# A change to a kernel

A Trainium2 kernel in raw Bass. Each change is traced through the code before it is run; then its result is given, and at the end why.

## The inputs

From the reference program:

~~~python
D_MODEL = 1024
BATCH = 1
SEQ = 256
DEPTH = 2
HEAD_DIM = 64
S5_WIDTH = D_MODEL // 4
S5_GROUP = 16
S5_GROUPS = S5_WIDTH // S5_GROUP
S5_STATE = 64
MOBA_WIDTH = 3 * D_MODEL // 8
MOBA_HEADS = MOBA_WIDTH // HEAD_DIM
GDN_WIDTH = 3 * D_MODEL // 8
GDN_HEADS = GDN_WIDTH // HEAD_DIM
MIX_WIDTH = S5_WIDTH + MOBA_WIDTH + GDN_WIDTH
IN_SIZES = (S5_WIDTH, MOBA_WIDTH, MOBA_WIDTH, MOBA_WIDTH,
            GDN_WIDTH, GDN_WIDTH, GDN_WIDTH, GDN_WIDTH, GDN_HEADS, GDN_HEADS)
IN_COLS = sum(IN_SIZES)
MOBA_BLOCK = 256
MOBA_TOPK = 3
MOBA_QBLOCK = 32
GDN_CHUNK = 64
CONV_WIDTH = 4
D_FF = 7 * D_MODEL // 2
N_EXPERTS = 8
TOP_K = 2
N_DENSE = (DEPTH + 1) // 2
N_MOE = DEPTH // 2
DEEPNORM_ALPHA = (2 * DEPTH) ** 0.25
DEEPNORM_BETA = (8 * DEPTH) ** -0.25
LN_EPS = 1e-5
RMS_EPS = 1e-6
kernel_name = "hymba_s5_moba_gdn_deepnorm_moe"
F32 = jnp.float32
~~~

The reference program's inputs, by name, type and shape:

~~~text
x: float32 [1, 256, 1024]
w_in: float32 [2, 1024, 2956]
w_out: float32 [2, 1024, 1024]
s5_lam_re: float32 [2, 16, 64]
s5_lam_im: float32 [2, 16, 64]
s5_log_dt: float32 [2, 16]
s5_b_re: float32 [2, 16, 64, 16]
s5_b_im: float32 [2, 16, 64, 16]
s5_c_re: float32 [2, 16, 16, 64]
s5_c_im: float32 [2, 16, 16, 64]
s5_d: float32 [2, 16, 16]
s5_glu_w: float32 [2, 256, 256]
s5_glu_b: float32 [2, 256]
gdn_conv_w: float32 [2, 4, 1152]
gdn_a_log: float32 [2, 6]
gdn_dt_bias: float32 [2, 6]
gdn_norm_w: float32 [2, 64]
ln1_g: float32 [2, 1024]
ln1_b: float32 [2, 1024]
ln2_g: float32 [2, 1024]
ln2_b: float32 [2, 1024]
ffn_w_gate: float32 [1, 1024, 3584]
ffn_w_up: float32 [1, 1024, 3584]
ffn_w_down: float32 [1, 3584, 1024]
moe_router: float32 [1, 1024, 8]
moe_w_gate: float32 [1, 8, 1024, 3584]
moe_w_up: float32 [1, 8, 1024, 3584]
moe_w_down: float32 [1, 8, 3584, 1024]
~~~

## The kernel

This version passes the check below. Parts that the changes do not touch are left out, as marked.

~~~python
from contextlib import ExitStack
import numpy as np
import concourse.bass as bass
from concourse import mybir
ALU = mybir.AluOpType
ACT = mybir.ActivationFunctionType
F32 = mybir.dt.float32
F32R = mybir.dt.float32r
I32 = mybir.dt.int32
U32 = mybir.dt.uint32
AX_X = mybir.AxisListType.X
P = 128
D = 1024
T = 256
L = 2
NB = T // P
KT = D // P
S5W, MBW, GDW = 256, 384, 384
HD = 64
NH = 6
# ... lines 21 to 23 left out
FF = 3584
FC = FF // 512
NE = 8
# ... lines 27 to 34 left out
WIN = [(0, 512), (512, 512), (1024, 384), (1408, 512), (1920, 512), (2432, 524)]
SLOT = KT * 524
SLOTS = 4
PIECE = 2048
RAWS, PARTS = 7, 3
TOKENS_AT = 16
SEQ = [(w, 0, p) for w in "GU" for p in range(2)]
# ... lines 42 to 45 left out
NP = len(SEQ)
OPENING = SEQ[0:4]
# ... lines 48 to 90 left out
A_XT, A_SLOTS = 0, KT * T
# ... lines 92 to 94 left out
ARENA = A_PHASE + 2 * ST * T
A_RAW = A_SLOTS
A_XS = A_RAW + RAWS * PIECE
A_HI = A_XS + 2 * D * NB
A_LO = A_HI + PARTS * PIECE
A_HT = A_LO + PARTS * PIECE
A_SG = A_HT + 4096
A_H = A_SG + 1024
# ... lines 103 to 112 left out
def build(nc, x_in, w_in, w_out, consts, params, s5_b, glu_w, ln, wg, wu, wd, mg, mu, md, zeros, xg_rows, y_rows, out):
    ctx = ExitStack()
    with ctx:
# ... lines 116 to 118 left out
        def sem(name):
            sems[name] = ctx.enter_context(nc.semaphore(name))
            return sems[name]
        arena = sb("arena", ARENA)
# ... lines 123 to 126 left out
        xT = arena[:, A_XT:A_XT + KT * T].rearrange("p (k t) -> p k t", k=KT)
        cst = sb("cst", CW)
        par = sb("par", PW)
        score_rows = sb("score_rows", NH * 3 * P)
# ... lines 131 to 136 left out
        rt = sb("rt", 160)
        ps = ctx.enter_context(nc.psum_tensor("ps", [P, 8, 512], F32))
        def C(name, rows=slice(0, P)):
            return cst[rows, CO[name]:CO[name] + (CH if name in _halves else P)]
# ... lines 141 to 184 left out
        S = zf(O_ST, 384).rearrange("p (j e) -> p j e", j=3)
        osq = up
        raw = [arena[:, A_RAW + PIECE * i:A_RAW + PIECE * (i + 1)] for i in range(RAWS)]
        hi = [parts(f"hi{i}", A_HI + PIECE * i, PIECE) for i in range(PARTS)]
        lo = [parts(f"lo{i}", A_LO + PIECE * i, PIECE) for i in range(PARTS)]
        xs = [parts(f"xs{i}", A_XS + NB * D * i, NB * D) for i in range(2)]
        xs_x = [t[:, :].rearrange("p (k t) -> p k t", k=KT) for t in xs]
# ... lines 192 to 198 stand in the diff
        hh = arena[:, A_H:A_H + 1024]
        def sm(a, n):
            return small[:, a:a + n]
        ab = sm(0, 24).rearrange("p (b c) -> p b c", b=2)
        xx, l1, beta, g_i, gsum = sm(24, 12), sm(36, 12), sm(48, 12), sm(60, 12), sm(72, 48)
# ... lines 204 to 214 left out
        hi_ready, lo_ready, piece_used = sem("hi_ready"), sem("lo_ready"), sem("piece_used")
# ... lines 216 to 221 left out
        x_ready, xt_psum, xt_act, xt_dve = (sem(n) for n in ("x_ready", "xt_psum", "xt_act", "xt_dve"))
# ... lines 223 to 254 left out
        xs_hi, xs_lo = sem("xs_hi"), sem("xs_lo")
        gate_silu, h_ready, ht_psum, ht_hi, ht_lo, down_part = (
            sem(n) for n in ("gate_silu", "h_ready", "ht_psum", "ht_hi", "ht_lo", "down_part"))
        lg_psum, gate_exp_in, gate_exp, sel_ready, pos_psum, route_ready = (
            sem(n) for n in ("lg_psum", "gate_exp_in", "gate_exp", "sel_ready", "pos_psum", "route_ready"))
        xg_zeroed, rows_ready, x_scattered, x_scaled, xg_loaded = (
# ... lines 261 to 273 stand in the diff
        class Order:
            def __init__(self, eng, s):
                self.eng, self.s, self.n = eng, s, 0
            def __call__(self, ins):
# ... lines 278 to 282 left out
            def then(self, ins):
                self(ins)
                self.wait()
# ... lines 286 to 290 left out
        def piece(wg_, wu_, wd_, r):
            w, j, p = SEQ[r] if isinstance(r, int) else r
            if w == "D":
# ... lines 294 to 296 left out
        def tiles_of(t, w):
            return t[:, 0:PIECE].rearrange("p (k n) -> p k n", k=2 if w == "D" else 4)
        def turned_in(j):
            return 2 if j % FC == 0 else j % 2
# ... lines 301 to 306 left out
        def _(sp):
            def load_mixer(l):
                for c in range(8):
                    if c >= SLOTS:
                        sp.wait_ge(proj_psum, 13 * l + (2, 4, 6, 8)[c - SLOTS])
                    elif l and c < 3:
                        sp.wait_ge(lo_ready, (NP - 4, NP - 2, NP)[c])
                    elif l:
                        sp.wait_ge(piece_used, AT["U", FC - 1, 1] + 1)
                    if l == 0 and c == 0:
                        first, rest = slice(0, 2 * P), slice(2 * P, 4 * P)
                        sp.dma_start(slot_wide(0)[:, :, first], in_chunk(0, 0)[0][:, :, first]).then_inc(half_loaded, 16)
# ... lines 319 to 321 left out
                    dst, src = (slot_wide(c % SLOTS, WIN[c][1]), in_chunk(l, c)[0]) if c < 6 else \
                        (slot_tall(c % SLOTS), tall(w_out[l], c - 6))
                    sp.dma_start(dst, src).then_inc(slot_loaded[c % SLOTS], 16)
            def first_pieces(l, *w):
                for r in range(RAWS):
# ... lines 327 to 332 left out
                    sp.dma_start(tiles_of(raw[r], SEQ[r][0]), piece(*w, r)).then_inc(raw_loaded[r], 16)
            def expert_weights(e):
                return [w[0, bass.ds(e, 1)].rearrange("one a b -> (one a) b") for w in (mg, mu, md)]
            def next_piece(r, *w):
                if r != RAWS + 1:
                    sp.wait_ge(lo_ready, r - RAWS + 1 + (r == RAWS))
                sp.dma_start(tiles_of(raw[r % RAWS], SEQ[r][0]), piece(*w, r)).then_inc(raw_loaded[r % RAWS], 16)
            def expert_piece(i, r, own, following):
                w, j, p = (OPENING + ROUND)[r] if r < NP + R0 else ROUND[r - NP - R0]
                later = r >= NP + R0 or j == FC
                if r != RAWS + 1:
                    sp.wait_ge(lo_ready, at(i, NP, r - RAWS + 1 + (r == RAWS)))
                sp.dma_start(tiles_of(raw[r % RAWS], w), piece(*(following if later else own), (w, j % FC, p)))\
                    .then_inc(raw_loaded[r % RAWS], 16)
            def tokens_of(i, turned=None):
# ... lines 348 to 350 left out
                sp.dma_start(xg_in, rows).then_inc(xg_loaded, 16)
            def stream(first):
# ... lines 353 to 359 left out
                for r in range(RAWS, NP):
                    sp.wait_ge(lo_ready, at(last, NP, r - RAWS + 1))
# ... lines 362 to 383 left out
            with sp.If(most > P):
                for r in range(RAWS):
                    sp.wait_ge(lo_ready, at(NE, NP, r - RAWS + 1))
# ... lines 387 to 442 left out
        def _(pool):
# ... lines 444 to 450 left out
            for l in range(L):
                if l:
                    pool.wait_ge(piece_used, NP)
# ... lines 454 to 474 left out
                for g in range(3):
                    pool.wait_ge(la_ready, 3 * l + g + 1)
                    ij = slice(4 * g, 4 * g + 4)
                    ins = pool.tensor_tensor(M[1][:, ij, :], LA[:, ij, 1, :],
                                             C("lv1").unsqueeze(1).to_broadcast([P, 4, CH]), ALU.mult)
# ... lines 480 to 482 left out
                for v in range(2, 6):
# ... lines 484 to 488 left out
                    pool.tensor_tensor(M[v % 2], LA[:, :, 1, :],
                                       C(f"lv{v}").unsqueeze(1).to_broadcast([P, 12, CH]), ALU.mult)\
# ... lines 491 to 496 left out
                pool.dma_start(lnrow, ln[2 * l + 1].partition_broadcast(P)).then_inc(ln_loaded, 16)
            pool.wait_ge(xg_zeroed, 16)
            pool.wait_ge(rows_ready, 1)
            for k in range(2):
# ... lines 501 to 507 stand in the diff
            for b in range(NB):
                for k in range(2):
                    pool.indirect_dma_start(y_in[:, b, k, :], None, y_rows,
                                            bass.IndirectOffsetOnAxis(ap=row_of[:, 2 * k + b:2 * k + b + 1], axis=0))\
                        .then_inc(y_gathered[b], 16)
        @block.scalar
        def _(act):
            af = nc.scalar.activation
            step = Order(act, act_step)
            def high_part(i, r):
                act.wait_ge(raw_loaded[r % RAWS], at(i, 16 * NP // RAWS, 16 * (r // RAWS + 1)))
                if i is not None or r >= PARTS:
                    act.wait_ge(piece_used, at(i, NP, r - PARTS + 1))
                af(hi[r % PARTS][:, :], raw[r % RAWS], ACT.Copy).then_inc(hi_ready, 1)
            def tokens_high(n):
                act.wait_ge(xg_psum, n)
                af(xg[0][:, :], ps[:, 2:4, :].rearrange("p a n -> p (a n)"), ACT.Copy).then_inc(xg_hi, 1)
            def channel_mixer():
                for r in range(NP):
                    w, j, p = SEQ[r]
                    if r + PARTS < NP:
                        high_part(None, r + PARTS)
                    if (w, p) == ("G", 1):
                        act.wait_ge(piece_used, r + 1)
                        if j:
                            act.wait_ge(h_ready, j)
                        af(sg[:, :], ps[:, 4:6, :].rearrange("p a n -> p (a n)"), ACT.Silu).then_inc(gate_silu, 1)
                    if r in AFTER_H:
                        j = AFTER_H.index(r)
                        act.wait_ge(ht_psum, j + 1)
                        bank = h_bank(j)
                        af(hT_d[j % 2][0][:, :], ps[:, bank:bank + 2, :].rearrange("p a n -> p (a n)"), ACT.Copy)\
                            .then_inc(ht_hi, 1)
            def expert(i, entries, r0, more):
                def turned(j):
                    act.wait_ge(ht_psum, at(i, FC, j + 1))
                    af(hT_e[turned_in(j)][0][:, :], ps[:, 6, :], ACT.Copy).then_inc(ht_hi, 1)
                for r, (w, j, p) in enumerate(entries, r0):
                    if (w, j, p) == ("U", FC - 1, 1):
                        act.wait_ge(piece_used, at(i, NP, r + 1))
                        tokens_high(i + 2)
                    if more or r + PARTS < NP:
                        high_part(i, r + PARTS)
                    if (w, p) == ("G", 1):
                        act.wait_ge(piece_used, at(i, NP, r + 1))
                        act.wait_ge(h_ready, at(i, FC, j))
                        af(sg[:, 0:512], ps[:, 4, :], ACT.Silu).then_inc(gate_silu, 1)
                    if (w, p) == ("D", 0) and (more or j < FC - 1):
                        turned(j + 1)
                if entries is OPENING:
                    turned(0)
                    return
                act.wait_ge(y_stored, i * 16 + 16)
                for c in range(2):
                    if c == 0:
                        act.wait_ge(down_part, i + 4)
                    else:
                        act.wait_ge(piece_used, at(i, NP, r0 + len(entries)))
                    af(ye[:, 512 * c:512 * (c + 1)], ps[:, c, :], ACT.Copy).then_inc(ye_ready, 1)
                act.wait_ge(ye_ready, i * 2 + 2)
# ... lines 568 to 574 stand in the diff
            for l in range(L):
                n_x = 2 * l
                for q in range(2):
                    act.wait_ge(xt_psum, 4 * n_x + q + 1)
                    af(xT[:, 2 * q:2 * q + 2, :], ps[:, q, :], ACT.Copy).then_inc(xt_act, 1)
# ... lines 580 to 588 left out
                def evac(n, *pairs):
                    act.wait_ge(proj_psum, 13 * l + n + 1)
                    for k, (dst, src) in enumerate(pairs):
                        ins = af(dst, src, ACT.Copy)
# ... lines 593 to 613 left out
                for c in range(2):
                    act.wait_ge(conv_done, 2 * l + c + 1)
                    af(qkv[:, 3 * c:3 * c + 3, :], qkv[:, 3 * c:3 * c + 3, :], ACT.Silu).then_inc(silu_done, 1)
# ... lines 617 to 635 left out
                af(gsum, ps[:, 2, 0:48], ACT.Copy).then_inc(gs_evac, 1)
# ... lines 637 to 645 left out
                for h in range(NH):
                    act.wait_ge(pt_psum, NH * l + h + 1)
                    af(pT[:, h, :], ps[:, (2, 5)[h % 2], 0:384], ACT.Copy).then_inc(pt_evac, 1)
                act.wait_ge(conv_v, l + 1)
                af(qkv[:, 6:9, :], qkv[:, 6:9, :], ACT.Silu).then_inc(silu_done, 1)
                act.wait_ge(proj_evac, 13 * (l + 1))
                af(zt, zt, ACT.Silu).then_inc(z_silu, 1)
                for n in range(15):
# ... lines 654 to 659 left out
                    if n == 5:
                        for q, bank in enumerate((0, 4, 7)):
                            act.wait_ge(kv_psum, 3 * l + q + 1)
                            af(zf(O_KV + 512 * q, 512), ps[:, bank, :], ACT.Copy).then_inc(kv_evac, 1)
                for c in range(2):
                    act.wait_ge(w_psum, 2 * l + c + 1)
                    af(w_by_chunk[:, c], ps[:, c, 0:384].rearrange("p (g s) -> p g s", g=6), ACT.Copy)\
# ... lines 667 to 675 left out
                for r in range(PARTS):
                    high_part(None if l == 0 else 0, r)
# ... lines 678 to 680 left out
                    act.wait_ge(o_ss, NB * l + b + 1)
                    af(ss[:, 6 * b:6 * b + 6], ss[:, 6 * b:6 * b + 6], ACT.Sqrt, bias=cst[:, C_EPS6:C_EPS6 + 1],
                       scale=1.0 / HD).then_inc(o_std, 1)
                def norm(n, blocks=range(NB)):
                    for b in blocks:
# ... lines 686 to 711 stand in the diff
            with act.If(most > P):
                for r in range(PARTS):
                    high_part(NE, r)
                experts(NE)
            for b in range(NB):
# ... lines 717 to 719 left out
        def _(dve):
            v_ = nc.vector
            tt, ts, stt = v_.tensor_tensor, v_.tensor_scalar, v_.scalar_tensor_tensor
# ... lines 723 to 725 left out
            def s5_parameters():
# ... lines 727 to 735 left out
                step.then(ts(k_, th, float(1 / (2 * np.pi)), big, ALU.mult, ALU.add))
# ... lines 737 to 744 left out
                stt(ahalf, half, -1.0, half, ALU.mult, ALU.max).then_inc(s5_reduced, 1)
# ... lines 746 to 776 left out
                ts(gbh[:, :], par[:, PO["gb"]:PO["gb"] + 4], 0.5, None, ALU.mult).then_inc(glu_bias, 1)
# ... lines 778 to 798 left out
            def convolve(l, first):
                cw = par[:, PO["conv"] + 36 * l:PO["conv"] + 36 * (l + 1)].rearrange("p (c w) -> p c w", c=9)
                dve.wait_ge(proj_evac, 13 * l + 7 + first // 2)
# ... lines 802 to 828 left out
            def s5_recur(l, t):
# ... lines 830 to 839 left out
                if t:
                    step.wait()
                    turn_forward(v_, step, 1).then_inc(states_ready, 1)
                    dve.wait_ge(states_ready, l + 1)
            def norm(n, banks, sum_of, between=None):
                for b in range(NB):
                    dve.wait_ge(ln_loaded, 16 * (n + 1))
                    for c in range(2):
                        xc = x[:, b, 512 * c:512 * (c + 1)]
                        if banks is not None:
                            sum_of(2 * b + c)
                            step.then(stt(xc, xc, ALPHA, ps[:, banks[2 * b + c], :], ALU.mult, ALU.add))
                        step(v_.bn_stats(stats[:, 6 * c:6 * c + 6], xc))
                    if b and between is not None:
                        between()
                    step.wait()
                    if b:
                        dve.wait_ge(ln_std, NB * n + b)
                    v_.bn_aggr(mvar, stats).then_inc(ln_var, 1)
                    dve.wait_ge(ln_var, NB * n + b + 1)
                    step.then(stt(x[:, b, :], x[:, b, :], mvar[:, 0:1], lnrow[:, 0, :], ALU.subtract, ALU.mult))
                    dve.wait_ge(ln_std, NB * n + b + 1)
                    step.then(v_.reciprocal(rstd, std[:, b:b + 1]))
                    s_done = out_ready if n == 3 else x_ready
                    stt(x[:, b, :], x[:, b, :], rstd, lnrow[:, 1, :], ALU.mult, ALU.add).then_inc(s_done, 1)
                    dve.wait_ge(s_done, (0 if n == 3 else NB * n) + b + 1)
            def x_transposed(n, banks):
                for q in range(2, 4):
                    dve.wait_ge(xt_psum, 4 * n + q + 1)
                    v_.tensor_copy(xT[:, 2 * q:2 * q + 2, :], ps[:, banks[q], :]).then_inc(xt_dve, 1)
            def low_part(i, r):
                dve.wait_ge(hi_ready, at(i, NP, r + 1))
                tt(lo[r % PARTS][:, :], raw[r % RAWS], hi[r % PARTS][:, :].bitcast(F32), ALU.subtract)\
                    .then_inc(lo_ready, 1)
            def tokens_low(n):
                dve.wait_ge(xg_hi, n)
                tt(xg[1][:, :], ps[:, 2:4, :].rearrange("p a n -> p (a n)"), xg[0][:, :].bitcast(F32), ALU.subtract)\
                    .then_inc(xg_lo, 1)
            def channel_mixer():
                for r in range(NP):
                    w, j, p = SEQ[r]
                    if (w, p) == ("U", 1):
                        dve.wait_ge(piece_used, r + 1)
                        dve.wait_ge(gate_silu, j + 1)
                        if j:
                            dve.wait_ge(ht_psum, j)
                        tt(hh[:, :], ps[:, 6:8, :].rearrange("p a n -> p (a n)"), sg[:, :], ALU.mult).then_inc(h_ready, 1)
                    if r + PARTS < NP:
                        low_part(None, r + PARTS)
                    if r in AFTER_H:
                        j = AFTER_H.index(r)
                        dve.wait_ge(ht_hi, j + 1)
                        bank = h_bank(j)
                        tt(hT_d[j % 2][1][:, :], ps[:, bank:bank + 2, :].rearrange("p a n -> p (a n)"),
                           hT_d[j % 2][0][:, :].bitcast(F32), ALU.subtract).then_inc(ht_lo, 1)
            def expert(i, entries, r0, more):
                def turned(j):
                    dve.wait_ge(ht_hi, at(i, FC, j + 1))
                    tt(hT_e[turned_in(j)][1][:, :], ps[:, 6, :], hT_e[turned_in(j)][0][:, :].bitcast(F32), ALU.subtract)\
                        .then_inc(ht_lo, 1)
                for r, (w, j, p) in enumerate(entries, r0):
                    if (w, p) == ("U", 1):
                        dve.wait_ge(piece_used, at(i, NP, r + 1))
                        dve.wait_ge(gate_silu, at(i, FC, j + 1))
                        dve.wait_ge(ht_psum, at(i, FC, j))
                        tt(hh[:, 0:512], ps[:, 5, :], sg[:, 0:512], ALU.mult).then_inc(h_ready, 1)
                    if (w, j, p) == ("U", FC - 1, 1):
                        tokens_low(i + 2)
                    if more or r + PARTS < NP:
                        low_part(i, r + PARTS)
                    if (w, p) == ("D", 0) and (more or j < FC - 1):
                        turned(j + 1)
# ... lines 912 to 918 stand in the diff
            for l in range(L):
                x_transposed(2 * l, (0, 1, 6, 7))
                if l == 0:
                    dve.wait_ge(par_loaded, 16)
                    s5_parameters()
                    phase_table(v_, step, 0)
# ... lines 925 to 929 left out
                step(v_.memset(cin[:, :, 0:3], 0.0))
# ... lines 931 to 933 left out
                for h in range(NH):
                    bank = (2, 3, 0, 1, 4, 5)[h]
                    dve.wait_ge(sc_psum, NH * l + h + 1)
                    step(stt(sc[:, h, 0:P], ps[:, bank, 0:P], SCALE, C("causal"), ALU.mult, ALU.add))
                    step(ts(sc[:, h, P:2 * P], ps[:, bank, P:2 * P], SCALE, None, ALU.mult))
                    stt(sc[:, h, 2 * P:3 * P], ps[:, bank, 2 * P:3 * P], SCALE, C("causal"), ALU.mult, ALU.add)\
# ... lines 940 to 942 left out
                step(v_.tensor_reduce(nmax[:, 0:6], sc[:, :, 0:P], AX_X, ALU.max))
                step.then(v_.tensor_reduce(nmax[:, 6:12], sc[:, :, P:3 * P], AX_X, ALU.max))
                ts(nmax, nmax, -1.0, None, ALU.mult).then_inc(sc_max, 1)
# ... lines 946 to 956 left out
                stt(l1, xx, -1.0, xx, ALU.mult, ALU.max).then_inc(gate_in, 1)
# ... lines 958 to 967 left out
                v_.tensor_copy(by_bh(g_i), xx.rearrange("p (b j r) -> p b j r", b=2, j=3)).then_inc(g_ready, 1)
# ... lines 969 to 983 left out
                tt(ekl, gsum[:, 12:24], gsum[:, 0:12], ALU.subtract).then_inc(gs_dve, 1)
# ... lines 985 to 1000 left out
                for g in range(3):
                    ij = slice(4 * g, 4 * g + 4)
                    dve.wait_ge(m0_ready, 3 * l + g + 1)
                    tt(U[:, ij, :], idb, M[0][:, ij, :], ALU.subtract).then_inc(u_ready, 1)
                    dve.wait_ge(t_psum, 3 * l + g + 1)
                    tt(Tm[:, ij, :], idb, ps[:, (3, 6, 7)[g], 0:256].rearrange("p (i c) -> p i c", i=4),
                       ALU.subtract).then_inc(t_ready, 1)
                dve.wait_ge(pv_psum, l + 1)
                step(v_.tensor_copy(xT[:, 2:4, :], ps[:, 0, :]))
                v_.tensor_copy(xT[:, 4, :], ps[:, 4, 0:T]).then_inc(pv_evac, 1)
# ... lines 1011 to 1015 left out
                for v in range(5):
                    for g in range(3):
# ... lines 1018 to 1024 left out
                        tt(U[:, i4, :], U[:, i4, :], ps[:, (1, 3, 6)[g], 256:512].rearrange("p (i c) -> p i c", i=4),
                           ALU.subtract).then_inc(xy_used, 1)
# ... lines 1027 to 1032 left out
                    if v == 3:
                        by_decay(kd, ekl)
                        step.wait()
                        v_.memset(S, 0.0).then_inc(s_zero, 1)
                for b in range(NB):
                    dve.wait_ge(up_psum_, NB * l + b + 1)
                    v_.tensor_copy(up[:, b, :], ps[:, (2, 5)[b], 0:384]).then_inc(up_evac, 1)
# ... lines 1040 to 1043 left out
                for n in range(NC):
# ... lines 1045 to 1048 left out
                    tt(vp[rows, b, :], up[rows, b, :], ps[rows, 3, 0:384], ALU.subtract).then_inc(vp_ready, 1)
# ... lines 1050 to 1065 left out
                    if c:
                        dve.wait_ge(qs_used, NC * l + n + 1)
                        dve.wait_ge(av_psum, NB * l + b + 1)
                        tt(o[:, b, :], o[:, b, :], ps[:, 7, 0:384], ALU.add).then_inc(o_ready, 1)
                    if n < NC - 1:
                        dve.wait_ge(s_ready, 2 * ((NC - 1) * l + n + 1))
                    if n == 0:
                        dve.wait_ge(glu_sig, 2 * (l + 1))
                        step.then(stt(sig, sig, 1.0, ys, ALU.add, ALU.mult))
                        ts(xT[:, 0:2, :], sig, 0.5, None, ALU.mult).then_inc(mix_ready, 1)
# ... lines 1076 to 1078 left out
                    if n in (1, 2):
                        low_part(None if l == 0 else 0, n - 1)
# ... lines 1081 to 1087 left out
                    v_.tensor_reduce(ss[:, 6 * b:6 * b + 6], osq[:, b, :].rearrange("p (h d) -> p h d", h=NH),
                                     AX_X, ALU.add).then_inc(o_ss, 1)
                    dve.wait_ge(o_std, NB * l + b + 1)
                    step.then(v_.reciprocal(rsum[:, 6 * b:6 * b + 6], ss[:, 6 * b:6 * b + 6]))
                    step.then(tt(o3, o3, rsum[:, 6 * b:6 * b + 6].unsqueeze(2).to_broadcast([P, NH, HD]), ALU.mult))
                    tt(o[:, b, :], o[:, b, :], zt[:, b, :], ALU.mult).then_inc(og_ready, 1)
                low_part(None if l == 0 else 0, 2)
                mixed(1)
# ... lines 1096 to 1116 stand in the diff
            m1, m2, ex, g1, g2 = (rt[:, 96 + 2 * k:98 + 2 * k] for k in (3, 4, 2, 5, 6))
            dif = rt[:, 98:100]
            rev = cst[:, C_REV:C_REV + NE].unsqueeze(1).to_broadcast([P, 2, NE])
            def b8(a):
                return a.unsqueeze(2).to_broadcast([P, 2, NE])
            dve.wait_ge(lg_psum, 1)
            step.then(v_.tensor_copy(lg, ps[:, 0, 0:16].rearrange("p (b e) -> p b e", b=2)))
            def first_max(src, m, one_hot):
                step.then(v_.tensor_reduce(m, src, AX_X, ALU.max))
                step.then(tt(t8, src, b8(m), ALU.is_equal))
                step.then(tt(t8, t8, rev, ALU.mult))
                step.then(v_.tensor_reduce(g1, t8, AX_X, ALU.max))
                step.then(tt(one_hot, rev, b8(g1), ALU.is_equal))
            first_max(lg, m1, oh1)
            step.then(stt(l2, oh1, NEG, lg, ALU.mult, ALU.add))
            first_max(l2, m2, oh2)
            tt(dif, m2, m1, ALU.subtract).then_inc(gate_exp_in, 1)
            tt(sel_, oh1, oh2, ALU.add).then_inc(sel_ready, 1)
            dve.wait_ge(gate_exp, 1)
            step.then(ts(g1, ex, 1.0, None, ALU.add))
            step.then(v_.reciprocal(g1, g1))
# ... lines 1138 to 1141 left out
            step.then(ts(t8, rank, float(P), float(P * (NE - 1)), ALU.is_ge, ALU.mult))
            step.then(tt(t8, t8, rank, ALU.add))
            step.then(stt(t8, rev, -float(P), t8, ALU.mult, ALU.add))
            step(tt(lg, oh1, t8, ALU.mult))
            step.then(tt(l2, oh2, t8, ALU.mult))
            step(v_.tensor_reduce(m1, lg, AX_X, ALU.add))
# ... lines 1148 to 1160 stand in the diff
                for r in range(PARTS):
                    low_part(NE, r)
                experts(NE)
                dve.wait_ge(y_stored, 16 * (2 * NE + 1))
            v_.memset(m1, 0.0).then_inc(y_all, 1)
            dve.wait_ge(x_scaled, 1)
            for b in range(NB):
                dve.wait_ge(y_gathered[b], 32)
                step.then(stt(x[:, b, :], y_in[:, b, 0, :], g1[:, b:b + 1], x[:, b, :], ALU.mult, ALU.add))
                step.then(stt(x[:, b, :], y_in[:, b, 1, :], g2[:, b:b + 1], x[:, b, :], ALU.mult, ALU.add))
            norm(3, None, None)
        @block.tensor
        def _(pe):
            mm, tr = nc.tensor.matmul, nc.tensor.transpose
            def chunk(l, c):
                pe.wait_ge(slot_loaded[c % SLOTS], 16 * (2 * l + c // SLOTS + 1))
            def transpose_x(n, banks, blocks=range(NB)):
                for b in blocks:
                    if n:
                        pe.wait_ge(x_ready, NB * (n - 1) + b + 1)
# ... lines 1181 to 1193 stand in the diff
                    pe.wait_ge(xt_dve, n + 2)
            def features(bank, col, w, c0, last=None):
                for k in range(KT):
                    ins = mm(ps[:, bank, col:col + T], w[:, k, c0:c0 + P], xT[:, k, :], start=(k == 0),
                             stop=(k == KT - 1))
                return ins
            def tokens(bank, n, w, c0, b):
                for k in range(KT):
                    ins = mm(ps[:, bank, 0:n], xT[:, k, b * P:(b + 1) * P], w[:, k, c0:c0 + n], start=(k == 0),
# ... lines 1203 to 1205 left out
            def tokens_turned(n, loaded):
                pe.wait_ge(xg_loaded, loaded)
                if n is not None:
                    pe.wait_ge(xg_lo, n)
                for k in range(KT):
                    ins = tr(ps[:, 2 + k // 4, (k % 4) * P:(k % 4 + 1) * P], xg_in[:, k * P:(k + 1) * P], ident)
                ins.then_inc(xg_psum, 1)
            def inward(w, j, p, r, b, nb, tok, nt):
                for k in range(4):
                    kk = 4 * p + k
                    for n, (a, part) in enumerate(PRODUCTS):
                        ins = mm(ps[:, (4 if w == "G" else 4 + nb) + b, :],
                                 tok[a][:, kk * nt + b * P:kk * nt + (b + 1) * P],
                                 tiles_of(part[r % PARTS], w)[:, k, :], start=(kk == 0 and n == 0),
                                 stop=(kk == KT - 1 and n == 2))
                return ins
# ... lines 1222 to 1226 left out
                                 tiles_of(part[r % PARTS], "D")[:, q, 512 * c:512 * (c + 1)],
# ... lines 1228 to 1230 left out
            def channel_mixer():
                for r in range(NP):
                    w, j, p = SEQ[r]
                    pe.wait_ge(lo_ready, r + 1)
                    if (w, p) == ("G", 0):
                        if j == 0:
                            pe.wait_ge(xs_lo, 2)
                            for first in range(PARTS):
                                pe.wait_ge(lo_ready, first + 1)
# ... lines 1240 to 1242 left out
                            pe.wait_ge(xs_lo, 4)
                        elif j > 1:
                            pe.wait_ge(ht_lo, j)
                        if j:
                            pe.wait_ge(gate_silu, j)
                    if (w, p) == ("U", 0) and j:
                        pe.wait_ge(h_ready, j)
                    if (w, p) == ("D", 0):
                        pe.wait_ge(ht_lo, j + 1)
# ... lines 1252 to 1257 left out
                    elif r == NP - 1:
                        for b in range(NB):
                            for c in range(2):
                                ins = outward(j, 0, r - 1, b, c, hT_d[j % 2])
                            if b:
                                ins.then_inc(piece_used, 1)
# ... lines 1264 to 1271 left out
                    ins.then_inc(piece_used, 1)
                    if r in AFTER_H:
                        j = AFTER_H.index(r)
                        pe.wait_ge(h_ready, j + 1)
# ... lines 1276 to 1279 left out
                        ins.then_inc(ht_psum, 1)
            def expert(i, entries, r0, more):
                def turn(j):
                    pe.wait_ge(h_ready, at(i, FC, j + 1))
                    pe.wait_ge(ht_lo, at(i, FC, j))
                    for q in range(4):
                        ins = tr(ps[:, 6, q * P:(q + 1) * P], hh[:, q * P:(q + 1) * P], ident)
                    ins.then_inc(ht_psum, 1)
                for r, (w, j, p) in enumerate(entries, r0):
                    pe.wait_ge(lo_ready, at(i, NP, r + 1))
                    if (w, p) == ("G", 0):
                        if j % FC == 0:
                            pe.wait_ge(xg_hi, i + 1 + j // FC)
                            pe.wait_ge(xg_lo, i + 1 + j // FC)
                        pe.wait_ge(gate_silu, at(i, FC, j))
                    if (w, p) == ("U", 0):
                        pe.wait_ge(h_ready, at(i, FC, j))
                    if (w, p) == ("D", 0):
                        pe.wait_ge(ht_lo, at(i, FC, j + 1))
                    if w != "D":
                        ins = inward(w, j, p, r, 0, 1, xg, P)
                    else:
                        for c in range(2):
                            ins = outward(j, p, r, 0, c, hT_e[turned_in(j)])
                            if (j, p, c) == (FC - 1, 1, 0):
                                ins.then_inc(down_part, 1)
                    ins.then_inc(piece_used, 1)
                    if (w, p) == ("D", 0) and (more or j < FC - 1):
                        turn(j + 1)
                    if (w, j, p) == ("U", FC - 1, 0):
                        tokens_turned(i + 1, i * 16 + 32)
# ... lines 1311 to 1317 stand in the diff
            pe.wait_ge(ident_loaded, 16)
            for l in range(L):
                transpose_x(2 * l, (0, 1, 6, 7))
                w = [slot_wide(c % SLOTS, WIN[c][1]) for c in range(len(WIN))]
# ... lines 1322 to 1336 left out
                def s5_in(t):
                    for r in range(2):
                        for jj, bank in enumerate(((6, 7, 0, 1), (6, 7, 2, 3))[t]):
                            rows = slice(32 * jj, 32 * jj + 32)
                            ins = mm(ps[:, bank, r * T:(r + 1) * T], b_mat[rows, t, r, :], uT[rows, t, :], start=True,
# ... lines 1342 to 1411 left out
                for q, bank in enumerate((0, 4)):
# ... lines 1413 to 1418 left out
                    mm(decay, C("same"), tg[:, 6 * q:6 * q + 6, :], start=False, stop=True).then_inc(gb_psum, 1)
# ... lines 1420 to 1573 left out
                    for c in range(2):
                        for k in range(5, 8):
                            ins = project(k, 2 * b + c, False, k == 7)
                        ins.then_inc(res_psum, 1)
                if l == 0:
# ... lines 1579 to 1593 stand in the diff
            mm(ps[:, 1, 8:16], C("ones"), sel_[:, 0:8], start=True, stop=False)
# ... lines 1595 to 1601 stand in the diff
            with pe.If(most > P):
                experts(NE)
def tiles(a):
    return np.moveaxis(a.reshape(*a.shape[:-1], a.shape[-1] // P, P), -1, 0)
def kernel(x, w_in, w_out, s5_lam_re, s5_lam_im, s5_log_dt, s5_b_re, s5_b_im, s5_c_re, s5_c_im, s5_d, s5_glu_w,
# ... lines 1607 to 1650 left out
        args.append(nc.dram_tensor(name, (ROWS, D), F32, kind="Internal").ap())
# ... lines 1652 to 1655 left out
~~~

## The check

Each version is built for the chip and then run in the instruction-level simulator with its race detector on. The run must end, and the outputs must be finite and agree with the reference within bounds. A version can fail by a data race, a semaphore race, a deadlock, NaN or inf, wrong values, a read of memory that it has not written, or a refusal by the build. The simulator fills memory that was never written with NaN and refuses most reads of bytes that still belong to an earlier tile.

## Change 1, to the kernel above

~~~diff
--- before.py
+++ after.py
@@ -192,7 +192,8 @@
         hT_d = [[parts(f"hTd{i}{q}", A_HT + 2048 * i + 1024 * q, 1024) for q in range(2)] for i in range(2)]
         hT_e = [[parts(f"hTe{i}{q}", (A_HT, A_HT + 1024, A_PK)[i] + 512 * q, 512) for q in range(2)] for i in range(3)]
         ye = arena[:, A_HT + 2048:A_HT + 2048 + D]
-        xg_in = arena[:, A_XS:A_XS + D]
+        xg_in = arena[:, A_HT + 3072:A_HT + 3072 + D]
+        pick = score_rows[:, 2 * D:2 * D + T].rearrange("p (b s) -> p b s", b=2)
         y_in = arena[:, A_RAW:A_RAW + 4 * D].rearrange("p (b k d) -> p b k d", b=2, k=2)
         xg = [parts(f"xg{q}", A_XT + D * q, D) for q in range(2)]
         sg = arena[:, A_SG:A_SG + 1024]
@@ -261,13 +262,14 @@
             sem(n) for n in ("xg_zeroed", "rows_ready", "x_scattered", "x_scaled", "xg_loaded"))
         xg_psum, xg_hi, xg_lo = (sem(n) for n in ("xg_psum", "xg_hi", "xg_lo"))
         ye_ready, y_stored, y_all = sem("ye_ready"), sem("y_stored"), sem("y_all")
+        pick_ready = sem("pick_ready")
         y_gathered = [sem(f"y_gathered_{b}") for b in range(NB)]
         out_ready, out_stored = sem("out_ready"), sem("out_stored")
         dve_step, act_step, pool_step = sem("dve_step"), sem("act_step"), sem("pool_step")
         def at(i, each, n):
             return n if i is None else i * each + (each + n)
-        def by_block(q):
-            return ps[:, (4, 3, 0, 1)[q], :].rearrange("p (k t) -> p k t", k=4)
+        def by_block(q, l=0):
+            return ps[:, q if l else (4, 3, 0, 1)[q], :].rearrange("p (k t) -> p k t", k=4)
         AFTER_H = [AT["G", 1, 0]] + [AT["D", j - 1, 0] for j in range(1, FC)]
         def h_bank(j):
             return 4 if j else 0
@@ -501,7 +503,7 @@
                 for b in range(NB):
                     pool.indirect_dma_start(xg_rows, bass.IndirectOffsetOnAxis(ap=row_of[:, 2 * k + b:2 * k + b + 1], axis=0),
                                             x[:, b, :], None).then_inc(x_scattered, 16)
-            pool.wait_ge(xt_psum, 20)
+            pool.wait_ge(xt_psum, 16)
             pool.wait_ge(x_scattered, 64)
             pool.tensor_scalar(x, x, ALPHA, None, ALU.mult).then_inc(x_scaled, 1)
             pool.wait_ge(y_all, 1)
@@ -568,7 +570,8 @@
                 rows = y_rows[i * P:(i + 1) * P, :] if isinstance(i, int) else y_rows[bass.ds(i * P, P), :]
                 act.dma_start(rows, ye).then_inc(y_stored, 16)
             def experts(first):
-                expert(first, OPENING, 0, True)
+                if first:
+                    expert(first, OPENING, 0, True)
                 with act.Fori(first, first + NE - 1) as i:
                     expert(i, ROUND, R0, True)
                 expert(first + NE - 1, LAST, R0, False)
@@ -686,26 +689,35 @@
                         act.wait_ge(ln_var, NB * n + b + 1)
                         af(std[:, b:b + 1], mvar[:, 1:2], ACT.Sqrt, bias=cst[:, C_EPS5:C_EPS5 + 1])\
                             .then_inc(ln_std, 1)
-                if l:
-                    norm(2 * l)
-                else:
-                    for q in range(4):
-                        b, k = q // 2, q % 2 * 4
-                        if q % 2 == 0:
-                            norm(0, (b,))
-                        act.wait_ge(xt_psum, 4 * (n_x + 1) + q + 1)
-                        af(xs_x[0][:, k:k + 4, b * P:(b + 1) * P], by_block(q), ACT.Copy).then_inc(xs_hi, 1)
+                def row_copy(q):
+                    b, k = q // 2, q % 2 * 4
+                    act.wait_ge(xt_psum, 12 + q + 1)
+                    af(xT[:, k:k + 4, b * P:(b + 1) * P], by_block(q, 1), ACT.Copy).then_inc(xt_act, 1)
+                for q in range(4):
+                    b, k = q // 2, q % 2 * 4
+                    if q % 2 == 0:
+                        norm(2 * l, (b,))
+                    if l and q == 2:
+                        row_copy(2)
+                    act.wait_ge(xt_psum, 4 * (n_x + 1) + q + 1)
+                    af(xs_x[0][:, k:k + 4, b * P:(b + 1) * P], by_block(q, l), ACT.Copy).then_inc(xs_hi, 1)
+                    if l and q == 1:
+                        row_copy(0)
+                        row_copy(1)
+                if l == 0:
                     channel_mixer()
                     norm(1)
-            for b in range(NB):
-                for q in range(4 - 2 * b):
-                    act.wait_ge(xt_psum, 12 + 4 * b + q + 1)
-                    af(xT[:, 2 * q:2 * q + 2, b * P:(b + 1) * P],
-                       ps[:, (4, 3, 6, 7)[q], :].rearrange("p (k t) -> p k t", k=2)[:, :, b * P:(b + 1) * P],
-                       ACT.Copy).then_inc(xt_act, 1)
             act.wait_ge(gate_exp_in, 1)
             af(rt[:, 100:102], rt[:, 98:100], ACT.Exp).then_inc(gate_exp, 1)
+            high_part(0, PARTS)
+            act.wait_ge(piece_used, NP + 2)
+            af(sg[:, :], ps[:, 4:6, :].rearrange("p a n -> p (a n)"), ACT.Silu).then_inc(gate_silu, 1)
+            high_part(0, PARTS + 1)
+            high_part(0, PARTS + 2)
             tokens_high(1)
+            high_part(0, PARTS + 3)
+            act.wait_ge(ht_psum, FC + 1)
+            af(hT_e[turned_in(0)][0][:, :], ps[:, 6, :], ACT.Copy).then_inc(ht_hi, 1)
             experts(0)
             act.wait_ge(route_ready, 1)
             most = act.value_load(count_i[0:1, 0:1], min_val=0, max_val=T)
@@ -912,7 +924,8 @@
                 if entries is OPENING:
                     turned(0)
             def experts(first):
-                expert(first, OPENING, 0, True)
+                if first:
+                    expert(first, OPENING, 0, True)
                 with dve.Fori(first, first + NE - 1) as i:
                     expert(i, ROUND, R0, True)
                 expert(first + NE - 1, LAST, R0, False)
@@ -1096,21 +1109,19 @@
                 def xs_low(b):
                     for q in (2 * b, 2 * b + 1):
                         part = slice(q % 2 * 4, q % 2 * 4 + 4)
-                        dve.wait_ge(xs_hi, q + 1)
-                        tt(xs_x[1][:, part, b * P:(b + 1) * P], by_block(q),
+                        dve.wait_ge(xs_hi, 4 * l + q + 1)
+                        tt(xs_x[1][:, part, b * P:(b + 1) * P], by_block(q, l),
                            xs_x[0][:, part, b * P:(b + 1) * P].bitcast(F32), ALU.subtract).then_inc(xs_lo, 1)
                 norm(2 * l, (0, 1, 2, 5), lambda q: dve.wait_ge(res_psum, 4 * l + q + 1),
-                     (lambda: xs_low(0)) if l == 0 else None)
+                     lambda: xs_low(0))
+                if l:
+                    dve.wait_ge(xt_psum, 16)
+                    v_.tensor_copy(xT[:, 4:8, P:T], by_block(3, 1)).then_inc(xt_dve, 1)
+                xs_low(1)
                 if l == 0:
-                    xs_low(1)
                     channel_mixer()
                     norm(1, (0, 1, 2, 3), lambda q: dve.wait_ge(down_part, q + 1) if q < 3 else
                          dve.wait_ge(piece_used, NP))
-            for q in range(2, 4):
-                dve.wait_ge(xt_psum, 16 + q + 1)
-                v_.tensor_copy(xT[:, 2 * q:2 * q + 2, P:T],
-                               ps[:, (4, 3, 6, 7)[q], :].rearrange("p (k t) -> p k t", k=2)[:, :, P:T])\
-                    .then_inc(xt_dve, 1)
             def r8(a, n=16):
                 return rt[:, a:a + n].rearrange("p (b e) -> p b e", b=2)
             lg, t8, oh1, oh2, sel_, l2 = (r8(16 * k) for k in range(6))
@@ -1148,13 +1159,33 @@
             step.then(v_.tensor_reduce(m2, l2, AX_X, ALU.add))
             step(ts(row_of[:, 0:2], m1, float(P * NE), None, ALU.add))
             ts(row_of[:, 2:4], m2, float(P * NE), None, ALU.add).then_inc(rows_ready, 1)
+            r1, r2 = rt[:, 110:112], rt[:, 112:114]
+            step(ts(r1, m1, float(P * NE), None, ALU.add))
+            step.then(ts(r2, m2, float(P * NE), None, ALU.add))
+            for b in range(NB):
+                step.then(ts(pick[:, b, :], C("iota"), r1[:, b:b + 1], None, ALU.is_equal))
+                ins = stt(pick[:, b, :], C("iota"), r2[:, b:b + 1], pick[:, b, :], ALU.is_equal, ALU.add)
+                if b:
+                    ins.then_inc(pick_ready, 1)
+                else:
+                    step(ins)
             step.wait()
             dve.wait_ge(rows_ready, 1)
             step.then(v_.tensor_reduce(m1[:, 0:1], ps[:, 1, 16:24], AX_X, ALU.max))
             v_.tensor_copy(count_i[:, 0:1], m1[:, 0:1]).then_inc(route_ready, 1)
             dve.wait_ge(route_ready, 1)
+            low_part(0, PARTS)
             most = dve.value_load(count_i[0:1, 0:1], min_val=0, max_val=T)
+            low_part(0, PARTS + 1)
+            dve.wait_ge(piece_used, NP + 4)
+            dve.wait_ge(gate_silu, FC + 1)
+            tt(hh[:, :], ps[:, 6:8, :].rearrange("p a n -> p (a n)"), sg[:, :], ALU.mult).then_inc(h_ready, 1)
+            low_part(0, PARTS + 2)
             tokens_low(1)
+            low_part(0, PARTS + 3)
+            dve.wait_ge(ht_hi, FC + 1)
+            tt(hT_e[turned_in(0)][1][:, :], ps[:, 6, :], hT_e[turned_in(0)][0][:, :].bitcast(F32), ALU.subtract)\
+                .then_inc(ht_lo, 1)
             experts(0)
             dve.wait_ge(y_stored, 16 * (NE + 1))
             with dve.If(most > P):
@@ -1181,13 +1212,13 @@
                     else:
                         pe.wait_ge(x_loaded[b], 16)
                     for k in range(KT):
-                        if n == 1:
-                            dst = by_block(2 * b + k // 4)[:, k % 4, :]
+                        if n in (1, 3):
+                            dst = by_block(2 * b + k // 4, n // 3)[:, k % 4, :]
                         else:
                             c0 = (k % 2) * T + b * P
                             dst = ps[:, banks[k // 2], c0:c0 + P]
                         ins = tr(dst, x[:, b, k * P:(k + 1) * P], ident)
-                        if k % 4 == 3 if n == 1 else (b or n == 3) and k % 2:
+                        if k % 4 == 3 if n in (1, 3) else b and k % 2:
                             ins.then_inc(xt_psum, 1)
                 if n in (0, 2):
                     pe.wait_ge(xt_act, n + 2)
@@ -1311,7 +1342,8 @@
                 if entries is OPENING:
                     turn(0)
             def experts(first):
-                expert(first, OPENING, 0, True)
+                if first:
+                    expert(first, OPENING, 0, True)
                 with pe.Fori(first, first + NE - 1) as i:
                     expert(i, ROUND, R0, True)
                 expert(first + NE - 1, LAST, R0, False)
@@ -1579,15 +1611,23 @@
                     transpose_x(1, None, (0,))
                     channel_mixer()
             rw = par[:, PO["router"]:PO["router"] + KT * NE].rearrange("p (k e) -> p k e", k=KT)
+            def first_inward(r, b):
+                pe.wait_ge(lo_ready, NP + r + 1)
+                pe.wait_ge(xs_lo, 4 + 2 * (b + 1))
+                return inward(*SEQ[r], r, b, NB, xs, T)
+            transpose_x(3, None, (0,))
+            first_inward(0, 0)
+            transpose_x(3, None, (1,))
+            pe.wait_ge(xs_lo, 4 + 2)
             for b in range(NB):
-                transpose_x(3, (4, 3, 6, 7), (b,))
-                pe.wait_ge(xt_act, (8, 10)[b])
+                pe.wait_ge(xt_act, (6, 7)[b])
                 if b:
-                    pe.wait_ge(xt_dve, 6)
+                    pe.wait_ge(xt_dve, 5)
                 for k in range(KT):
                     ins = mm(ps[:, 0, NE * b:NE * (b + 1)], xT[:, k, b * P:(b + 1) * P], rw[:, k, :],
                              start=(k == 0), stop=(k == KT - 1))
             ins.then_inc(lg_psum, 1)
+            first_inward(1, 0)
             pe.wait_ge(sel_ready, 1)
             sel_ = rt[:, 64:80]
             mm(ps[:, 1, 0:8], C("before"), sel_[:, 0:8], start=True, stop=True)
@@ -1595,7 +1635,19 @@
             mm(ps[:, 1, 8:16], C("before"), sel_[:, 8:16], start=False, stop=True)
             mm(ps[:, 1, 16:24], C("ones"), sel_[:, 0:8], start=True, stop=False)
             mm(ps[:, 1, 16:24], C("ones"), sel_[:, 8:16], start=False, stop=True).then_inc(pos_psum, 1)
+            first_inward(0, 1).then_inc(piece_used, 1)
+            first_inward(1, 1).then_inc(piece_used, 1)
+            for r in (2, 3):
+                first_inward(r, 0)
+                first_inward(r, 1).then_inc(piece_used, 1)
             tokens_turned(None, 16)
+            pe.wait_ge(h_ready, FC + 1)
+            pe.wait_ge(pick_ready, 1)
+            for q in range(4):
+                for b in range(NB):
+                    ins = mm(ps[:, 6, q * P:(q + 1) * P], hh[:, 512 * b + q * P:512 * b + (q + 1) * P], pick[:, b, :],
+                             start=(b == 0), stop=(b == 1))
+            ins.then_inc(ht_psum, 1)
             experts(0)
             pe.wait_ge(route_ready, 1)
             most = pe.value_load(count_i[0:1, 0:1], min_val=0, max_val=T)
~~~

### Trace

1. Hunks in order.
- Buffers: `xg_in` moves to `A_HT + 3072`; new `pick` = `score_rows[:, 2048:2304]`, [P, 2, 128].
- New semaphore `pick_ready`; `by_block(q, l)` uses banks 0..3 for layer 1.
- Pool: `xt_psum` wait 20 becomes 16.
- ACT, DVE and PE `experts`: OPENING runs only `if first`, so not for expert 0.
- ACT: layer 1 now also fills `xs_x[0]`; `row_copy` fills `xT`; inline parts 3..6, a Silu over banks 4:6, `tokens_high(1)`, and a bank 6 copy into `hT_e[2]`.
- DVE: `xs_low` in both layers, one xT copy, `pick`, then inline parts 3..6, `hh`, `tokens_low(1)`, `hT_e[2]` low.
- PE: transposes of n = 3 into banks 0..3, `first_inward` on `xs`, then four pairs of matmuls of `hh` with `pick` into bank 6.

2. Space. `xg_in` covers `A_HT+3072..A_HT+4096`; `ye` ends at `A_HT+3072` and `A_SG` is `A_HT+4096`, so neither overlaps. `hT_e[0]` and `[1]` end at `A_HT+2048`. `hTd11` shares the bytes, but only layer 0 uses it. `score_rows` has `NH * 3 * P` = 2304 columns, so `pick` ends exactly at its end.

3. `xt_psum` counts. n = 0 gives 4, n = 1 gives 8 in total, n = 2 gives 12, and n = 3 increments where `k % 4 == 3`, twice per block: 16. ACT waits 12+q+1 in `row_copy`, 13..15 for q = 0..2, and 4·3+q+1 in the xs loop, 13..16. Pool's 16 therefore means that every transpose read of `x` is done before `x` is scaled.

4. `xt_act` and `xt_dve`. After n = 2 both are 4. `row_copy(0)` and `(1)` make 6, `row_copy(2)` 7, and the DVE copy makes `xt_dve` 5. PE waits 6, then 7 and 5. Block 0 of `xT` needs the first two copies, block 1 the third and the DVE's; the counts agree.

5. Can the layer 1 transposes hit banks that others still read? Banks 0 and 1 are read by `norm` for block 0, before `x_ready`, which `transpose_x` waits on. Banks 2 and 5 are read for block 1, again before its `x_ready`. The router writes bank 0 after `xs_lo` 6 and `xt_act` 6, so xs_low(0) and the ACT copies have left banks 0 and 1. Banks 2 and 3 are rewritten by `tokens_turned` after `xs_lo` 8 (inside `first_inward(0, 1)`), `xt_act` 7 and `xt_dve` 5. Each pair is closed by a wait. The last mixer user of bank 4 in layer 1 is in left-out lines.

6. xs in layer 1: slot 3 spans 12576..16768 from `A_SLOTS`, `xs[0]` starts at 14336. Do projections still read slot 3? The PE's projections precede `transpose_x(3, None, (0,))` in its stream, and the Trainium skill's page "TensorE: Matmul & The Clock Gate" states that matmuls complete in program order; ACT writes xs only after `xt_psum` 13. That closes.

7. `first_inward`. Piece r = 0 goes to bank 4 (b = 0) and 5 (b = 1); r = 2, 3 go to 6 and 7. Piece 3 lives in part slot 0; `high_part(0, 3)` waits `piece_used` NP+1, raised after `first_inward(0, 1)`. PE waits `lo_ready` NP+4 for it, from `low_part(0, PARTS)`. DVE reaches that after the routing work, which depends only on `pos_psum`, issued earlier by PE. No cycle appears.

8. `pick`. `r1`, `r2` sit in `rt[:, 110:114]`, past the printed names that end at 110. Row numbers below 128 belong to expert 0: `t8` subtracts 128·rev and 1024 is added back. The stt of b = 1 carries `pick_ready`, and `step.then` before it has waited for b = 0. PE waits `pick_ready` 1. Whether `C("iota")` counts from 0 is in left-out lines. The output, [features, slots], matches what `turn` puts in bank 6.

9. Bank 6: U of block 0 is read by the DVE multiply over 6:8, whose `h_ready` reaches FC+1; PE waits that before the pick matmuls. Closed.

10. Waits that went with the removed OPENING of expert 0. In PE's `expert`, the lines
`if j % FC == 0:` / `pe.wait_ge(xg_hi, i + 1 + j // FC)` / `pe.wait_ge(xg_lo, i + 1 + j // FC)`
ran for i = 0, j = 0 in OPENING, giving `xg_hi` 1 and `xg_lo` 1. OPENING no longer runs for 0. In ROUND the only G entry with p = 0 and j % FC = 0 is j = FC, whose wait is for the next expert's tokens (value 2). Is the wait for expert 0's tokens found elsewhere? The new PE code does `tokens_turned(None, 16)`, which with n None waits only `xg_loaded`; then `h_ready` FC+1 and `pick_ready` 1; then `experts(0)`. No `xg_hi` or `xg_lo` 1.

11. Does something else order them? ROUND's definition is left out, but `turn(j + 1)` after D(j, 0) waits `h_ready` of j+1, so the j = 1 G and U pieces must precede D(0, 0). The first entry, r = 4, is thus an `inward` on `xg`, taken as G(1, 0). Its waits: `lo_ready` NP+5 and `gate_silu` FC+1.
- `lo_ready` NP+5 comes from `low_part(0, PARTS + 1)`, which DVE issues before the `hh` multiply and before `tokens_low(1)`.
- `gate_silu` FC+1 comes from ACT's inline Silu, before `tokens_high(1)`.
- `h_ready` FC+1 and `pick_ready` also precede `tokens_low(1)`.
Had U come first, its `h_ready` FC+1 also precedes it. D's `ht_lo` FC+1 would imply `tokens_low(1)`, but comes too late.

12. Consequence on the machine. PE issues the token transposes, the pick matmuls, then G(1, 0), reading `xg[0][:, 0:512]` and `xg[1][:, 0:512]`. ACT writes `xg[0]` from banks 2:4 after `xg_psum` 1, and DVE writes `xg[1]` after that. No wait stands between these writes and the reads. r = 5 waits `lo_ready` NP+6 from `low_part(0, 5)`, still before `tokens_low(1)`; only r = 6 (NP+7) follows it. So pieces 4 and 5 are both exposed. The bytes alias `xT` (`A_XT + D * q`), so an early read would get finite router activations and wrong products.

13. Weighing. The counts, banks, space and pick construction close on the printed lines, apart from the left-out iota. The missing order between the writes of `xg[0]`, `xg[1]` and PE's first expert 0 reads holds on every schedule, as no semaphore chain joins them. The forecast is that the race detector reports this; wrong values are the second effect of the same gap.

Verdict before the run: it fails with a data race (chance of passing: 5 in 100).

### Result

The version failed with a data race.

~~~text
PsumBankConflict: PSUM bank conflict (core 0): DVE READ(ps) and the earlier Activation READ(ps) both use PSUM bank 0, partitions 0-31, and nothing orders them: the earlier instruction is Activation instruction #235 and engine DVE is only synchronized with Activation instructions through #233.
Prior Instruction I-1818 : ACT Activation wait:S[xt_psum]>=13 out=[dt.float32@arena_set:[[44704, 128], [256, 4], [1, 128]]] in=[dt.float32@ps_set:[[4096, 128], [1, 512]], 0, 1, 0] func=ActivationFunctionType.Copy  update:S[xt_act]++1
Current Instruction I-3992 : DVE TensorTensor wait:S[xs_hi]>=5 out=[dt.float32r@xs1_56_set:[[2048, 128], [256, 4], [1, 128]]] in=[dt.float32@ps_set:[[4096, 128], [1, 512]], dt.float32@xs0_55_set:[[2048, 128], [256, 4], [1, 128]]] op=AluOpType.subtract  update:S[xs_lo]++1
~~~

## Trying a fix

The message sets `row_copy(0)`, Activation #235, against DVE's `xs_low(0)`: both read PSUM bank 0. DVE's `xs_hi` 5 covers only #233, the `xs_x[0]` copy of q = 0, and `row_copy(0)` follows q = 1. Step 5 checked these banks against PE writes only. The change gave layer 1 a second reader per bank. Bank 1 has the gap too, and in bank 3 the DVE copy and the ACT copy of q = 3 both wait only for `xt_psum` 16. Each `row_copy(q)` must precede its `xs_hi` increment, as `row_copy(2)` does; this needs no further wait. Bank 3 needs `xs_hi` 8. Steps 10 to 12 hold as well: PE lacks the waits for `xg_hi` 1 and `xg_lo` 1 before `experts(0)`.

~~~diff
--- before.py
+++ after.py
@@ -698,11 +698,8 @@
                     if q % 2 == 0:
                         norm(2 * l, (b,))
-                    if l and q == 2:
-                        row_copy(2)
+                    if l and q < 3:
+                        row_copy(q)
                     act.wait_ge(xt_psum, 4 * (n_x + 1) + q + 1)
                     af(xs_x[0][:, k:k + 4, b * P:(b + 1) * P], by_block(q, l), ACT.Copy).then_inc(xs_hi, 1)
-                    if l and q == 1:
-                        row_copy(0)
-                        row_copy(1)
                 if l == 0:
                     channel_mixer()
@@ -1116,5 +1113,5 @@
                      lambda: xs_low(0))
                 if l:
-                    dve.wait_ge(xt_psum, 16)
+                    dve.wait_ge(xs_hi, 8)
                     v_.tensor_copy(xT[:, 4:8, P:T], by_block(3, 1)).then_inc(xt_dve, 1)
                 xs_low(1)
@@ -1649,4 +1646,6 @@
                              start=(b == 0), stop=(b == 1))
             ins.then_inc(ht_psum, 1)
+            pe.wait_ge(xg_hi, 1)
+            pe.wait_ge(xg_lo, 1)
             experts(0)
             pe.wait_ge(route_ready, 1)
~~~

Each `xs_hi` increment now follows every ACT read of its bank, and DVE reads bank 3 after `xs_hi` 8. The `xt_act` total stays 7, so PE's waits for 6 and 7 keep their meaning. ACT's copy of q = 3 needs nothing that follows the DVE wait, and `tokens_low(1)` needs only work PE has already issued, so no cycle appears. The remaining risk is another hidden fault in `rt`, `score_rows` or bank 4, whose other users are partly left out. Chance of passing: 80 in 100.

The patched version passed the check.

The pass confirms that the bank reads and the `xg` reads are ordered in the simulator; the patched version was not run on a chip. The patch cures the reported fault, though neither the bank 3 wait nor the `xg` hunk was tested alone. In bank 3 it puts DVE's copy after ACT's; the opposite order, with a wait on ACT, would also be allowed. For banks 0 and 1, `xs_low` could instead wait for `xt_act` 5 and 6.

## Why change 1 failed

The rule comes from the message and from the Trainium skill's page "PSUM — Partial Sum Buffer": two engines may not use one bank and quadrant at once, reads included. Before the change, ACT's only read of each xs bank was the one that raised `xs_hi`.

The `xg` rule: PE's `expert(0, OPENING, 0, True)` also held the waits for the tokens, so code that replaces it must supply the order they gave, by these waits or by others that cover the same writes.

A chip could meet the fault too: by the same page, such reads, if they overlap in time, raise `PSUM_COLLISION` and mostly get wrong data. Nothing in the failing version keeps the two reads apart.

The trace in hindsight. The forecast was right, but by a wrong cause: steps 10 to 12 decided it with the missing `xg_hi`/`xg_lo` waits, while the message names bank 0 read by ACT and DVE.

Step 5, "Each pair is closed by a wait", is false: ACT's `row_copy(0)` and `row_copy(1)` against DVE's `xs_low(0)` (banks 0 and 1), and ACT's xs copy for q = 3 against DVE's `xT` copy (bank 3), have no wait. Step 13 repeats it in "The counts, banks, space and pick construction close on the printed lines", and its forecast "that the race detector reports this" names the wrong pair.

Step 7's "which depends only on `pos_psum`" is also false: DVE's routing work waits for `lg_psum` and `gate_exp` too. Neither needs anything that follows on PE or ACT, so the conclusion of no cycle stands.

The `xg` gap, read from the printed lines with ROUND left out, was reported by no run; the patched version closes it with `pe.wait_ge(xg_hi, 1)` and `pe.wait_ge(xg_lo, 1)`. The iota doubt of step 8 is eased by the pass.

To carry over. When a change adds a second reader of a PSUM bank on another engine, pair the readers as well as the writers wherever they share a bank and a quadrant. Either engine may go first, but the other's wait must cover, directly or through a chain of waits, an increment raised by the first engine's last read there or by a later compute instruction or drain on its queue, not only by an earlier one.
